# Move the copies of the second expert up-table into `both_rows` out of the four feed-forward relays and into the first PEER layer, as two paced batches on the GpSimd queue

A Trainium2 kernel in raw Bass, reviewed for correctness before it was run.

## The reference

~~~python
import math
import jax, jax.numpy as jnp
from jax import lax
import numpy as np
D_MODEL = 1024
BATCH = 1
SEQ = 256
DEPTH = 2
N_MIXERS = 2
N_HEADS = 16
HEAD_DIM = D_MODEL // N_HEADS
BLOCK_Q = 128
POOL_WINDOWS = (2, 4, 8, 16)
N_POOL_GROUPS = len(POOL_WINDOWS)
POOL_GROUP = D_MODEL // N_POOL_GROUPS
D_FF = 2816
PLE_DIM = 256
EPS = 1e-6
def rms_norm(x, g):
    xf = x.astype(jnp.float32)
    y = xf * lax.rsqrt(jnp.mean(xf * xf, axis=-1, keepdims=True) + EPS)
    return (y * g.astype(jnp.float32)).astype(x.dtype)
def swiglu(h, w_gu, w_down):
    gate, up = jnp.split(h @ w_gu, 2, axis=-1)
    return (jax.nn.silu(gate) * up) @ w_down
def stick_breaking_attention(h, w_qkv, q_gain, k_gain, w_o):
    B, S, _ = h.shape
    q, k, v = jnp.split(h @ w_qkv, 3, axis=-1)
    q = rms_norm(q.reshape(B, S, N_HEADS, HEAD_DIM), q_gain)
    k = rms_norm(k.reshape(B, S, N_HEADS, HEAD_DIM), k_gain)
    v = v.reshape(B, S, N_HEADS, HEAD_DIM)
    q, k, v = (t.transpose(0, 2, 1, 3) for t in (q, k, v))
    scale = 1.0 / math.sqrt(HEAD_DIM)
    outs = []
    for blk in range(S // BLOCK_Q):
        t0 = blk * BLOCK_Q
        t1 = t0 + BLOCK_Q
        qb = q[:, :, t0:t1]
        kb = k[:, :, :t1]
        vb = v[:, :, :t1]
        z = jnp.einsum('bhqd,bhkd->bhqk', qb, kb).astype(jnp.float32) * scale
        qpos = t0 + jnp.arange(BLOCK_Q)
        kpos = jnp.arange(t1)
        causal = kpos[None, :] < qpos[:, None]
        log_stay = jnp.where(causal, jax.nn.log_sigmoid(-z), 0.0)
        log_after = lax.cumsum(log_stay, axis=3, reverse=True) - log_stay
        weights = jnp.where(causal, jnp.exp(jax.nn.log_sigmoid(z) + log_after), 0.0)
        outs.append(jnp.einsum('bhqk,bhkd->bhqd', weights.astype(vb.dtype), vb))
    o = jnp.concatenate(outs, axis=2)
    o = o.transpose(0, 2, 1, 3).reshape(B, S, D_MODEL)
    return o @ w_o
def multiscale_pool_mixer(h, w_in, w_grp, scale):
    B, S, _ = h.shape
    u = (h @ w_in).reshape(B, S, N_POOL_GROUPS, POOL_GROUP)
    uf = u.astype(jnp.float32)
    c = jnp.cumsum(uf, axis=1)
    pos = jnp.arange(S)
    outs = []
    for gi, w in enumerate(POOL_WINDOWS):
        cg = c[:, :, gi]
        cpad = jnp.pad(cg, ((0, 0), (w, 0), (0, 0)))
        wsum = cpad[:, w:] - cpad[:, :S]
        cnt = jnp.minimum(pos + 1, w).astype(jnp.float32)
        outs.append(wsum / cnt[None, :, None] - uf[:, :, gi])
    pooled = jnp.stack(outs, axis=2).astype(h.dtype)
    y = jnp.einsum('bsgc,gcd->bsgd', pooled, w_grp).reshape(B, S, D_MODEL)
    return y * scale
def first_inputs(seed: int = 0) -> dict:
    key = jax.random.key(seed)
    ks = iter(jax.random.split(key, 32))
    n_a = (DEPTH + 1) // 2
    n_b = DEPTH // 2
    f32 = jnp.float32
    def w(shape, fan_in):
        return jax.random.normal(next(ks), shape, f32) * fan_in ** -0.5
    def gain(shape):
        return 1.0 + 0.05 * jax.random.normal(next(ks), shape, f32)
    return {
        "x": jax.random.normal(next(ks), (BATCH, SEQ, D_MODEL), f32),
        "p": jax.random.normal(next(ks), (DEPTH, BATCH, SEQ, PLE_DIM), f32),
        "norm_ffn1": gain((DEPTH, D_MODEL)),
        "w_ffn1_gu": w((DEPTH, D_MODEL, 2 * D_FF), D_MODEL),
        "w_ffn1_down": w((DEPTH, D_FF, D_MODEL), D_FF),
        "norm_mix": gain((DEPTH, D_MODEL)),
        "w_qkv": w((n_a, D_MODEL, 3 * D_MODEL), D_MODEL),
        "q_norm": gain((n_a, HEAD_DIM)),
        "k_norm": gain((n_a, HEAD_DIM)),
        "w_o": w((n_a, D_MODEL, D_MODEL), D_MODEL),
        "w_pool_in": w((n_b, D_MODEL, D_MODEL), D_MODEL),
        "w_pool_grp": w((n_b, N_POOL_GROUPS, POOL_GROUP, POOL_GROUP), POOL_GROUP),
        "pool_scale": gain((n_b, D_MODEL)),
        "norm_ffn2": gain((DEPTH, D_MODEL)),
        "w_ffn2_gu": w((DEPTH, D_MODEL, 2 * D_FF), D_MODEL),
        "w_ffn2_down": w((DEPTH, D_FF, D_MODEL), D_FF),
        "norm_ple": gain((DEPTH, D_MODEL)),
        "w_ple_gate": w((DEPTH, D_MODEL, D_MODEL), D_MODEL),
        "w_ple_proj": w((DEPTH, PLE_DIM, D_MODEL), PLE_DIM),
    }
def first_block(x, p, norm_ffn1, w_ffn1_gu, w_ffn1_down, norm_mix, w_qkv, q_norm,
              k_norm, w_o, w_pool_in, w_pool_grp, pool_scale, norm_ffn2,
              w_ffn2_gu, w_ffn2_down, norm_ple, w_ple_gate, w_ple_proj):
    for i in range(DEPTH):
        x = x + 0.5 * swiglu(rms_norm(x, norm_ffn1[i]), w_ffn1_gu[i], w_ffn1_down[i])
        h = rms_norm(x, norm_mix[i])
        j = i // N_MIXERS
        if i % N_MIXERS == 0:
            mix = stick_breaking_attention(h, w_qkv[j], q_norm[j], k_norm[j], w_o[j])
        else:
            mix = multiscale_pool_mixer(h, w_pool_in[j], w_pool_grp[j], pool_scale[j])
        x = x + mix
        x = x + 0.5 * swiglu(rms_norm(x, norm_ffn2[i]), w_ffn2_gu[i], w_ffn2_down[i])
        gate = jax.nn.sigmoid(rms_norm(x, norm_ple[i]) @ w_ple_gate[i])
        x = x + gate * (p[i] @ w_ple_proj[i])
    return x
CHUNK = 64
Q_BLOCK = 128
ROPE_THETA = 10000.0
LN_EPS = 1e-5
RMS_EPS = 1e-6
DN_ALPHA = (2 * DEPTH) ** 0.25
DN_BETA = (8 * DEPTH) ** -0.25
N_MLA = (DEPTH + 1) // 2
N_DSA = DEPTH // 2
MLA_HEADS = 8
MLA_NOPE = 128
MLA_ROPE = 64
MLA_V = 128
MLA_Q_RANK = 384
MLA_KV_RANK = 256
MLA_IN = MLA_Q_RANK + MLA_KV_RANK + MLA_ROPE
DSA_HEADS = 8
DSA_HEAD_DIM = D_MODEL // DSA_HEADS
IDX_HEADS = 8
IDX_DIM = 64
DSA_TOPK_MAX = 256
DSA_HD = DSA_HEADS * DSA_HEAD_DIM
DSA_IN = 3 * DSA_HD + IDX_HEADS * IDX_DIM + IDX_DIM + IDX_HEADS
PEER_HEADS = 8
PEER_NKEYS = 128
PEER_EXPERTS = PEER_NKEYS * PEER_NKEYS
PEER_QDIM = 256
PEER_TOPK = 16
PEER_TOK_BLOCK = 128
def _normal(key, shape, scale):
    return jax.random.normal(key, shape, jnp.float32) * scale
def _layernorm(x, g, b):
    xf = x.astype(jnp.float32)
    mu = jnp.mean(xf, axis=-1, keepdims=True)
    var = jnp.mean(jnp.square(xf - mu), axis=-1, keepdims=True)
    return ((xf - mu) * lax.rsqrt(var + LN_EPS) * g + b).astype(x.dtype)
def _rmsnorm(x, g):
    xf = x.astype(jnp.float32)
    ms = jnp.mean(jnp.square(xf), axis=-1, keepdims=True)
    return (xf * lax.rsqrt(ms + RMS_EPS) * g).astype(x.dtype)
def _rope_tables(seq, dim):
    inv = ROPE_THETA ** (-jnp.arange(0, dim, 2, dtype=jnp.float32) / dim)
    ang = jnp.arange(seq, dtype=jnp.float32)[:, None] * inv[None, :]
    return jnp.cos(ang), jnp.sin(ang)
def _apply_rope(x, cos, sin):
    x1, x2 = jnp.split(x.astype(jnp.float32), 2, axis=-1)
    c = cos[:, None, :]
    s = sin[:, None, :]
    return jnp.concatenate([x1 * c - x2 * s, x2 * c + x1 * s], axis=-1).astype(x.dtype)
def _chunk_causal_attention(q, k, v, scale):
    B, S, H, Dq = q.shape
    nqb = S // Q_BLOCK
    qb = q.reshape(B, nqb, Q_BLOCK, H, Dq).transpose(1, 0, 2, 3, 4)
    key_chunk = jnp.arange(S) // CHUNK
    def one_block(args):
        q_blk, blk = args
        q_chunk = (blk * Q_BLOCK + jnp.arange(Q_BLOCK)) // CHUNK
        s = jnp.einsum('bqhd,bkhd->bhqk', q_blk, k).astype(jnp.float32) * scale
        mask = key_chunk[None, :] <= q_chunk[:, None]
        s = jnp.where(mask[None, None], s, -jnp.inf)
        p = jax.nn.softmax(s, axis=-1).astype(v.dtype)
        return jnp.einsum('bhqk,bkhd->bqhd', p, v)
    out = lax.map(one_block, (qb, jnp.arange(nqb)))
    return out.transpose(1, 0, 2, 3, 4).reshape(B, S, H, v.shape[-1])
def _mla_mixer(x, w_in, q_norm, kv_norm, w_uq, w_ukv, w_o):
    B, S, _ = x.shape
    cos, sin = _rope_tables(S, MLA_ROPE)
    h = x @ w_in
    cq, ckv, k_rope = jnp.split(h, [MLA_Q_RANK, MLA_Q_RANK + MLA_KV_RANK], axis=-1)
    q = jnp.einsum('bsr,rhd->bshd', _rmsnorm(cq, q_norm), w_uq)
    kv = jnp.einsum('bsr,rhd->bshd', _rmsnorm(ckv, kv_norm), w_ukv)
    q_nope, q_rope = jnp.split(q, [MLA_NOPE], axis=-1)
    k_nope, v = jnp.split(kv, [MLA_NOPE], axis=-1)
    q_rope = _apply_rope(q_rope, cos, sin)
    k_rope = _apply_rope(k_rope[:, :, None, :], cos, sin)
    q = jnp.concatenate([q_nope, q_rope], axis=-1)
    k = jnp.concatenate([k_nope, jnp.broadcast_to(k_rope, (B, S, MLA_HEADS, MLA_ROPE))], axis=-1)
    o = _chunk_causal_attention(q, k, v, (MLA_NOPE + MLA_ROPE) ** -0.5)
    return o.reshape(B, S, MLA_HEADS * MLA_V) @ w_o
def _dsa_mixer(x, w_in, w_o):
    B, S, _ = x.shape
    cos_h, sin_h = _rope_tables(S, DSA_HEAD_DIM)
    cos_i, sin_i = _rope_tables(S, IDX_DIM)
    h = x @ w_in
    o1 = 3 * DSA_HD + IDX_HEADS * IDX_DIM
    q, k, v, q_idx, k_idx, w_idx = jnp.split(
        h, [DSA_HD, 2 * DSA_HD, 3 * DSA_HD, o1, o1 + IDX_DIM], axis=-1)
    q = _apply_rope(q.reshape(B, S, DSA_HEADS, DSA_HEAD_DIM), cos_h, sin_h)
    k = _apply_rope(k.reshape(B, S, DSA_HEADS, DSA_HEAD_DIM), cos_h, sin_h)
    v = v.reshape(B, S, DSA_HEADS, DSA_HEAD_DIM)
    q_idx = _apply_rope(q_idx.reshape(B, S, IDX_HEADS, IDX_DIM), cos_i, sin_i)
    k_idx = _apply_rope(k_idx[:, :, None, :], cos_i, sin_i)[:, :, 0, :]
    w_idx = w_idx * (IDX_HEADS ** -0.5 * IDX_DIM ** -0.5)
    topk = min(DSA_TOPK_MAX, S // 4)
    nqb = S // Q_BLOCK
    key_chunk = jnp.arange(S) // CHUNK
    scale = DSA_HEAD_DIM ** -0.5
    def per_batch(args):
        q_b, k_b, v_b, qi_b, ki_b, wi_b = args
        qb = q_b.reshape(nqb, Q_BLOCK, DSA_HEADS, DSA_HEAD_DIM)
        qib = qi_b.reshape(nqb, Q_BLOCK, IDX_HEADS, IDX_DIM)
        wib = wi_b.reshape(nqb, Q_BLOCK, IDX_HEADS)
        def per_block(bargs):
            q_blk, qi_blk, wi_blk, blk = bargs
            q_chunk = (blk * Q_BLOCK + jnp.arange(Q_BLOCK)) // CHUNK
            logits = jnp.einsum('qhd,kd->qhk', qi_blk, ki_b).astype(jnp.float32)
            idx_score = jnp.einsum('qh,qhk->qk', wi_blk.astype(jnp.float32), jax.nn.relu(logits))
            admissible = key_chunk[None, :] <= q_chunk[:, None]
            idx_score = jnp.where(admissible, idx_score, -jnp.inf)
            _, sel = lax.top_k(idx_score, topk)
            k_sel = k_b[sel]
            v_sel = v_b[sel]
            valid = key_chunk[sel] <= q_chunk[:, None]
            s = jnp.einsum('qhd,qkhd->qhk', q_blk, k_sel).astype(jnp.float32) * scale
            s = jnp.where(valid[:, None, :], s, -jnp.inf)
            p = jax.nn.softmax(s, axis=-1).astype(v_sel.dtype)
            return jnp.einsum('qhk,qkhd->qhd', p, v_sel)
        ob = lax.map(per_block, (qb, qib, wib, jnp.arange(nqb)))
        return ob.reshape(S, DSA_HD)
    o = lax.map(per_batch, (q, k, v, q_idx, k_idx, w_idx))
    return o @ w_o
def _peer(x, w_q, sub_keys, w_down, w_up):
    B, S, D = x.shape
    T = B * S
    xt = x.reshape(T, D)
    q = (xt @ w_q).reshape(T, PEER_HEADS, 2, PEER_QDIM // 2)
    s1 = jnp.einsum('thd,hnd->thn', q[:, :, 0], sub_keys[0]).astype(jnp.float32)
    s2 = jnp.einsum('thd,hnd->thn', q[:, :, 1], sub_keys[1]).astype(jnp.float32)
    v1, i1 = lax.top_k(s1, PEER_TOPK)
    v2, i2 = lax.top_k(s2, PEER_TOPK)
    cand = (v1[..., :, None] + v2[..., None, :]).reshape(T, PEER_HEADS, PEER_TOPK * PEER_TOPK)
    cand_idx = (i1[..., :, None] * PEER_NKEYS + i2[..., None, :]).reshape(
        T, PEER_HEADS, PEER_TOPK * PEER_TOPK)
    best, pos = lax.top_k(cand, PEER_TOPK)
    expert = jnp.take_along_axis(cand_idx, pos, axis=-1)
    gate = jax.nn.softmax(best, axis=-1)
    n_e = PEER_HEADS * PEER_TOPK
    nb = T // PEER_TOK_BLOCK
    xb = xt.reshape(nb, PEER_TOK_BLOCK, D)
    eb = expert.reshape(nb, PEER_TOK_BLOCK, n_e)
    gb = gate.reshape(nb, PEER_TOK_BLOCK, n_e)
    def per_block(args):
        x_blk, e_blk, g_blk = args
        u = w_down[e_blk]
        a = jnp.einsum('td,ted->te', x_blk, u).astype(jnp.float32)
        hg = (jax.nn.gelu(a, approximate=False) * g_blk).astype(w_up.dtype)
        return jnp.einsum('te,ted->td', hg, w_up[e_blk]).astype(x_blk.dtype)
    y = lax.map(per_block, (xb, eb, gb))
    return y.reshape(B, S, D)
def second_inputs(seed: int = 0) -> dict:
    key = jax.random.key(seed)
    ks = jax.random.split(key, 20)
    D = D_MODEL
    return {
        "x": _normal(ks[0], (BATCH, SEQ, D), 1.0),
        "mla_w_in": _normal(ks[1], (N_MLA, D, MLA_IN), D ** -0.5),
        "mla_q_norm": 1.0 + _normal(ks[2], (N_MLA, MLA_Q_RANK), 0.02),
        "mla_kv_norm": 1.0 + _normal(ks[3], (N_MLA, MLA_KV_RANK), 0.02),
        "mla_w_uq": _normal(ks[4], (N_MLA, MLA_Q_RANK, MLA_HEADS, MLA_NOPE + MLA_ROPE), MLA_Q_RANK ** -0.5),
        "mla_w_ukv": _normal(ks[5], (N_MLA, MLA_KV_RANK, MLA_HEADS, MLA_NOPE + MLA_V), MLA_KV_RANK ** -0.5),
        "mla_w_o": _normal(ks[6], (N_MLA, MLA_HEADS * MLA_V, D), DN_BETA * (MLA_HEADS * MLA_V) ** -0.5),
        "dsa_w_in": _normal(ks[7], (N_DSA, D, DSA_IN), D ** -0.5),
        "dsa_w_o": _normal(ks[8], (N_DSA, DSA_HD, D), DN_BETA * DSA_HD ** -0.5),
        "peer_w_q": _normal(ks[9], (DEPTH, D, PEER_HEADS * PEER_QDIM), D ** -0.5),
        "peer_sub_keys": _normal(ks[10], (DEPTH, 2, PEER_HEADS, PEER_NKEYS, PEER_QDIM // 2), (PEER_QDIM // 2) ** -0.5),
        "peer_w_down": _normal(ks[11], (DEPTH, PEER_EXPERTS, D), D ** -0.5),
        "peer_w_up": _normal(ks[12], (DEPTH, PEER_EXPERTS, D), DN_BETA * PEER_HEADS ** -0.5),
        "ln_gain": 1.0 + _normal(ks[13], (DEPTH, 2, D), 0.02),
        "ln_bias": _normal(ks[14], (DEPTH, 2, D), 0.02),
    }
def second_block(x, mla_w_in, mla_q_norm, mla_kv_norm, mla_w_uq, mla_w_ukv, mla_w_o,
              dsa_w_in, dsa_w_o, peer_w_q, peer_sub_keys, peer_w_down, peer_w_up,
              ln_gain, ln_bias):
    for i in range(DEPTH):
        j = i // N_MIXERS
        if i % N_MIXERS == 0:
            m = _mla_mixer(x, mla_w_in[j], mla_q_norm[j], mla_kv_norm[j],
                           mla_w_uq[j], mla_w_ukv[j], mla_w_o[j])
        else:
            m = _dsa_mixer(x, dsa_w_in[j], dsa_w_o[j])
        x = _layernorm(DN_ALPHA * x + m, ln_gain[i, 0], ln_bias[i, 0])
        f = _peer(x, peer_w_q[i], peer_sub_keys[i], peer_w_down[i], peer_w_up[i])
        x = _layernorm(DN_ALPHA * x + f, ln_gain[i, 1], ln_bias[i, 1])
    return x
def setup_inputs(seed=0):
    out = dict(first_inputs(seed))
    for name, value in second_inputs(seed + 1).items():
        if name != "x":
            out[name + "_2"] = value
    return out
def reference(
    x, p, norm_ffn1, w_ffn1_gu, w_ffn1_down, norm_mix, w_qkv, q_norm, k_norm, w_o, w_pool_in,
    w_pool_grp, pool_scale, norm_ffn2, w_ffn2_gu, w_ffn2_down, norm_ple, w_ple_gate, w_ple_proj,
    mla_w_in_2, mla_q_norm_2, mla_kv_norm_2, mla_w_uq_2, mla_w_ukv_2, mla_w_o_2, dsa_w_in_2,
    dsa_w_o_2, peer_w_q_2, peer_sub_keys_2, peer_w_down_2, peer_w_up_2, ln_gain_2, ln_bias_2,
):
    x = first_block(
        x, p, norm_ffn1, w_ffn1_gu, w_ffn1_down, norm_mix, w_qkv, q_norm, k_norm, w_o,
        w_pool_in, w_pool_grp, pool_scale, norm_ffn2, w_ffn2_gu, w_ffn2_down, norm_ple,
        w_ple_gate, w_ple_proj,
    )
    return second_block(
        x, mla_w_in_2, mla_q_norm_2, mla_kv_norm_2, mla_w_uq_2, mla_w_ukv_2, mla_w_o_2,
        dsa_w_in_2, dsa_w_o_2, peer_w_q_2, peer_sub_keys_2, peer_w_down_2, peer_w_up_2,
        ln_gain_2, ln_bias_2,
    )
_drawn_inputs = setup_inputs
def setup_inputs(seed=0):
    import zlib
    import numpy as np
    out = dict(_drawn_inputs(seed))
    spreads = {}
    factors = {'q_norm': 3.008,
     'k_norm': 3.19,
     'norm_ple': 3.528,
     'mla_q_norm_2': 8.0,
     'mla_kv_norm_2': 8.0}
    for name, (base, spread) in spreads.items():
        noise = np.random.default_rng([zlib.crc32(name.encode()), seed]).standard_normal(out[name].shape)
        drawn = base * np.exp(spread * noise) if base else spread * noise
        out[name] = __import__('jax').numpy.asarray(drawn.astype(out[name].dtype))
    for name, factor in factors.items():
        out[name] = (out[name] * factor).astype(out[name].dtype)
    return out
~~~

## The kernel before

This version passed the check below.

Parts that the change does not touch are left out, as marked.

~~~python
import numpy as np
from contextlib import ExitStack, contextmanager
import concourse.bass as bass
from concourse import mybir
F32 = mybir.dt.float32
F32R = mybir.dt.float32r
U32 = mybir.dt.uint32
ALU = mybir.AluOpType
ACT = mybir.ActivationFunctionType
AX_X = mybir.AxisListType.X
P = 128
D = 1024
T = 256
TB = T // P
KD = D // P
DEPTH = 2
D_FF = 2816
FC = D_FF // P
HEADS, HD = 16, 64
WINDOWS = (2, 4, 8, 16)
EPS, LN_EPS = 1e-6, 1e-5
ALPHA = (2 * DEPTH) ** 0.25
Q_RANK, KV_RANK, ROPE = 384, 256, 64
H2 = 8
IDX = 64
KEEP = min(256, T // 4)
NK = 128
K16 = 16
UNIT = 1024
RAW, SPLIT = 6, 4
PAIR = 384
STICK_GROUP = 2
NEG = -1e30
TAKEN = -3e38
TURN = 12
RING = 6
HOT = 4
IDENT, IOTA, HALF, ONE, QG, KG, G_MLA = 0, 128, 256, 257, 258, 259, 260
G_NORM = 265
G_LN = G_NORM + 8 * KD
N_CONST = G_LN + 2 * DEPTH * 2 * KD
ARENA = NK * T
A_Q, A_K, A_V, A_QT, A_KT = 0, 2048, 4096, 6144, 8192
A_STAY, A_LOGW = 10240, 16384
A_LN, A_SOFT = 22528, 25600
A_STICKC = 27136
A_FFN = 24576
A_XN, A_SQ = 28672, 30720
A_POOLC, A_SCALE = 10240, 12288
M_C, M_QR, M_ROT, M_QRT, M_KRD, M_KRT, M_RA, M_RB, M_SM, M_PT, M_ROPE = (
    0, 2048, 3072, 10240, 11264, 11520, 12288, 13312, 16384, 19456, 27136)
S_I, S_IROT, S_IT, S_KID, S_KIT, S_RA, S_RB, S_SM, S_PT, S_QROT, S_KROT, S_IDX, S_ROPE, S_RELU, S_W, S_SEL = (
    12288, 13568, 10240, 11264, 11520, 14592, 16640, 18688, 21760, 24832, 18688, 26880, 27648, 30720,
    31488, 32256)
E_Q, E_SK, E_S = 0, 4096, 28672
X_P0, X_P1, X_CA, X_CB, X_I1, X_I2, X_G = 0, 256, 512, 768, 1024, 1280, 1536
STICK_COLS, ROPE_COLS = PAIR + 2 * P, 768
def unit_plan():
    ffn = 3 * FC
    plan = []
    for i in range(DEPTH):
        plan += [("ffn", ffn)]
        plan += [("qkv", 3 * KD), ("wo", KD)] if i == 0 else [("pool", KD), ("grp", 2)]
        plan += [("ffn", ffn), ("gate", KD), ("ple", 3)]
    plan += [("mla_in", KD), ("mla_qr", 2), ("mla_qn", 3), ("mla_kn", 2), ("mla_v", 2), ("mla_o", KD)]
    plan += [("peer_q", 16), ("down", NK), ("up", NK)]
    plan += [("dsa_in", 4 * KD), ("dsa_o", KD)]
    plan += [("peer_q", 16), ("down", NK), ("up", NK)]
    return plan
SPREAD = 8
PAIRS = 3
POOL_HOT, ACT_HOT = 2, 2
TOPK_STEPS = 14
KEPT_MLA = 3 + 1 + DEPTH + 1
N_UNITS = sum(n for _, n in unit_plan()) + SPLIT
N_UNITS += N_UNITS % RAW
def unit_at(name, n):
    at = 0
    for part, count in unit_plan():
        if part == name:
            if n == 0:
                return at
            n -= 1
        at += count
    raise ValueError(name)
DOWN_1, UP_1 = unit_at("down", 1), unit_at("up", 1)
N_MAIN = DOWN_1
RELAY_IN, RELAY_OUT = 6, 6
A_RELAY_IN, A_RELAY_OUT = 0, 6144
RELAY_PLAN = [2] + [2, 1] * 9 + [1, 2] + [0]
PER_FFN = sum(RELAY_PLAN)
ITEMS = TB * H2
PICKS = ITEMS * K16
ROW_RING, DIAG_RING, GROUP = 9, 8, 2
E_INDEX, E_DIAG, E_ROWS, E_XP = 6144, 6400, 7424, 25856
Q_EARLY = 5
class Tally:
    def __init__(self, eng, start=()):
        self.eng, self.at, self.step, self.i = eng, dict(start), {}, None
    def value(self, sem):
        v = self.at.get(sem.name, 0)
        return v if self.i is None else v + self.step.get(sem.name, 0) * self.i
    def after(self, sem, n=1):
        self.at[sem.name] = self.at.get(sem.name, 0) + n
        return self.value(sem)
    skip = after
    @contextmanager
    def loop(self, turns, steps):
        base = dict(self.at)
        self.step = {s.name: n for s, n in steps}
        with self.eng.Fori(0, turns) as i:
            self.i = i
            yield i
        for name in set(self.at) | set(self.step):
            grew = self.at.get(name, 0) - base.get(name, 0)
            assert grew == self.step.get(name, 0), (name, grew, self.step.get(name, 0))
            self.at[name] = base.get(name, 0) + grew * turns
        self.i, self.step = None, {}
def program(nc, stream, x_in_dram, consts, stickc, poolc, scalec, ropec, lnc, subkeys, out):
    with ExitStack() as ctx:
        base = -(-nc.sbuf_base // 32) * 32
        hots_at = base + 4 * ARENA
        raw_at = hots_at + 4 * 2 * KD * T
        arena = ctx.enter_context(nc.sbuf_tensor("arena", [P, ARENA], F32))
        first_hot = ctx.enter_context(nc.sbuf_tensor("first_hot", [P, HOT, 4, NK], F32))
        second_hot = ctx.enter_context(nc.sbuf_tensor("second_hot", [P, HOT, 4, NK], F32))
        raw = ctx.enter_context(nc.sbuf_tensor("raw", [P, RAW, UNIT], F32))
        def in_place(name, shape, offset):
            return nc.alloc_sbuf_tensor_at(name, shape, F32R, offset=offset)
        act_hi = in_place("act_hi", [P, KD, T], hots_at)
        act_lo = in_place("act_lo", [P, KD, T], hots_at + 4 * KD * T)
        w_lo = in_place("w_lo", [P, RAW, UNIT], raw_at)
        h_hi = in_place("h_hi", [P, 2, T], base + 4 * (A_FFN + 4 * T))
        h_lo = in_place("h_lo", [P, 2, T], base + 4 * (A_FFN + 6 * T))
        def sb(name, shape, dt=F32):
            return ctx.enter_context(nc.sbuf_tensor(name, shape, dt))
        def sem(name):
            return ctx.enter_context(nc.semaphore(name))
        x = sb("x", [P, TB, D])
        w_hi = sb("w_hi", [P, SPLIT, UNIT], F32R)
        cst = sb("cst", [P, N_CONST])
        zero = sb("zero", [1, P], F32R)
        small = sb("small", [P, 96])
        stats = sb("stats", [P, 48])
        pad = sb("pad", [P, 2048])
        hot = sb("hot", [P, 4, T])
        rank = sb("rank", [P, 112])
        rank_u = sb("rank_u", [P, 80], U32)
        ps = ctx.enter_context(nc.psum_tensor("ps", [P, 8, 512], F32))
        landed = [sem(f"landed{s}") for s in range(RAW)]
        hi_done = sem("hi_done")
        lo_done = sem("lo_done")
        unit_used = sem("unit_used")
        x_in, consts_in, stick_in, pool_in, rope_in, ln_in, subkeys_in = (
            sem(n) for n in ("x_in", "consts_in", "stick_in", "pool_in", "rope_in", "ln_in", "subkeys_in"))
        act_step = sem("act_step")
        dve_step = sem("dve_step")
        pool_step = sem("pool_step")
        pool_past = sem("pool_past")
        x_ready = sem("x_ready")
        stat_ready = sem("stat_ready")
        mean_ready = sem("mean_ready")
        var_ready = sem("var_ready")
        rstd_ready = sem("rstd_ready")
        rows_ready = sem("rows_ready")
        turned = sem("turned")
        turned_hi = sem("turned_hi")
        act_ready = sem("act_ready")
        turned_kept = sem("turned_kept")
        acc_kept = sem("acc_kept")
        silu_done = sem("silu_done")
        h_ready = sem("h_ready")
        h_hi_ready = sem("h_hi_ready")
        h_lo_ready = sem("h_lo_ready")
        z_done = sem("z_done")
        ln_done = sem("ln_done")
        soft_done = sem("soft_done")
        z_used = sem("z_used")
        stay_ready = sem("stay_ready")
        c_done = sem("c_done")
        c_used = sem("c_used")
        w_exp = sem("w_exp")
        w_ready = sem("w_ready")
        o_done = sem("o_done")
        o_hi = sem("o_hi")
        i_done = sem("i_done")
        relu_done = sem("relu_done")
        relu_used = sem("relu_used")
        s_done = sem("s_done")
        s_used = sem("s_used")
        max_ready = sem("max_ready")
        e_done = sem("e_done")
        p_ready = sem("p_ready")
        p_turned = sem("p_turned")
        p_kept = sem("p_kept")
        scores_done = sem("scores_done")
        work_kept = sem("work_kept")
        scores_taken = sem("scores_taken")
        best_ready = sem("best_ready")
        gates_exp = sem("gates_exp")
        ranks_ready = sem("ranks_ready")
        hot_ready = sem("hot_ready")
        hot1_done = sem("hot1_done")
        hot2_done = sem("hot2_done")
        hot3_done = sem("hot3_done")
        gates_done = sem("gates_done")
        gates_used = sem("gates_used")
        eh_hi = sem("eh_hi")
        eh_ready = sem("eh_ready")
        out_done = sem("out_done")
        relay_in = [sem(f"relay_in{s}") for s in range(RELAY_IN)]
        relay_out = [sem(f"relay_out{s}") for s in range(RELAY_OUT)]
        relay_turned = sem("relay_turned")
        query_kept = sem("query_kept")
        score_kept = sem("score_kept")
        index_ready = sem("index_ready")
        row_in = [sem(f"row_in{s}") for s in range(ROW_RING)]
        up_copied = sem("up_copied")
        dot_done = sem("dot_done")
        gelu_done = sem("gelu_done")
        weight_ready = sem("weight_ready")
        diag_ready = sem("diag_ready")
        up_used = sem("up_used")
        ident = cst[:, IDENT:IDENT + P]
        iota = cst[:, IOTA:IOTA + P]
        def area(at, n):
            return arena[:, at:at + n]
        def tok(at, n):
            return area(at, TB * n).rearrange("p (b n) -> p b n", b=TB)
        def blk(at, n, w=T):
            return area(at, n * w).rearrange("p (k t) -> p k t", k=n)
        def acc(s, n=D):
            return ps[:, 4 * s:4 * s + 4, :].rearrange("p (b h) c -> p b (h c)", b=TB)[:, :, 0:n]
        diag, sq = tok(A_XN, P), tok(A_SQ, D)
        xT = blk(A_XN, KD)
        q_tok, k_tok, v_tok = tok(A_Q, D), tok(A_K, D), tok(A_V, D)
        qT, kT = blk(A_QT, KD), blk(A_KT, KD)
        silu, prod = blk(A_FFN, 2), blk(A_FFN + 2 * T, 2)
        keep = arena[:, :].rearrange("p (c t) -> p c t", t=T)
        stay, logw = blk(A_STAY, HEADS, PAIR), blk(A_LOGW, HEADS, PAIR)
        sigma = tok(A_Q, D)
        ln_g, ln_b = pad[:, 0:D], pad[:, D:2 * D]
        N_PAIRS = HEADS // 2
        near = pad[:, 0:HOT * 4 * NK].rearrange("p (s n) -> p s n", n=NK)
        both_rows = nc.dram_tensor("both_rows", [NK * NK, 2 * D], F32)
        index = area(E_INDEX, PICKS).bitcast(U32)
        dots, gelus, gates, weights = (hot[:, n, :] for n in range(4))
        diags, row = blk(E_DIAG, DIAG_RING, NK), blk(E_ROWS, ROW_RING, 2 * D)
        def item_units(n):
            u = Q_EARLY + n
            return [] if n % 2 or u >= 2 * H2 else [v for v in (u, u + 1) if v < 2 * H2]
        block = ctx.enter_context(nc.Block())
        @block.sync
        def _(sp):
            sp.dma_start(x[:, :, :], x_in_dram.rearrange("(b p) d -> p b d", b=TB)).then_inc(x_in, 16)
            for u in range(RAW):
                sp.dma_start(raw[:, u, :], stream[u]).then_inc(landed[u], 16)
            with sp.Fori(1, -(-N_MAIN // RAW)) as i:
                for s in range(RAW):
                    sp.wait_ge(unit_used, i * RAW + (s - RAW + 1))
                    sp.dma_start(raw[:, s, :], stream[i * RAW + s]).then_inc(landed[s], 16)
            sp.wait_ge(x_ready, TB * (4 * DEPTH + 2 * DEPTH))
            sp.dma_start(out.rearrange("(b p) d -> p b d", b=TB), x[:, :, :]).then_inc(out_done, 16)
            sp.wait_ge(out_done, 16)
        @block.gpsimd
        def _(pool):
            t = Tally(pool)
            pool.dma_start(cst[:, :], consts).then_inc(consts_in, 16)
            pool.wait_ge(consts_in, 16)
            def power(src, dst, n):
                pool.wait_ge(var_ready, t.after(var_ready))
                pool.tensor_tensor(small[:, dst:dst + n], small[:, src:src + n],
                                   cst[:, HALF:HALF + 1].broadcast_to([P, n]), ALU.pow).then_inc(rstd_ready, 1)
            def norm():
                for b in range(TB):
                    power(b, 16 + b, 1)
            def x_changed():
                pool.wait_ge(x_ready, t.after(x_ready, TB))
            def relay(f):
                first = f * PER_FFN
                def load(n):
                    s = (first + n) % RELAY_IN
                    if n >= RELAY_IN:
                        pool.wait_ge(relay_turned, first + n - RELAY_IN + 1)
                    pool.dma_start(area(A_RELAY_IN + UNIT * s, UNIT),
                                   stream[DOWN_1 + first + n]).then_inc(relay_in[s], 16)
                for n in range(RELAY_IN):
                    load(n)
                for n in range(PER_FFN):
                    s = (first + n) % RELAY_OUT
                    pool.wait_ge(relay_turned, first + n + 1)
                    for a in range(4):
                        rows = both_rows[P * (first + n):P * (first + n) + P, T * a:T * a + T]
                        pool.dma_start(rows.rearrange("(c r) k -> r c k", r=32),
                                       arena[32 * a:32 * a + 32, A_RELAY_OUT + UNIT * s:A_RELAY_OUT + UNIT * s + UNIT]
                                       .rearrange("r (c k) -> r c k", c=4)).then_inc(relay_out[s], 16)
                    pool.dma_start(both_rows[P * (first + n):P * (first + n) + P, D:2 * D],
                                   stream[UP_1 + first + n]).then_inc(up_copied, 16)
                    if n + RELAY_IN < PER_FFN:
                        load(n + RELAY_IN)
                for s in range(RELAY_OUT):
                    pool.wait_ge(relay_out[s], 64 * len(range(s, first + PER_FFN, RELAY_OUT)))
            def gather():
                pool.wait_ge(up_copied, 16 * NK)
                for n in range(ITEMS):
                    pool.wait_ge(index_ready, n + 1)
                    for k in range(K16):
                        p = K16 * n + k
                        if p >= ROW_RING:
                            pool.wait_ge(up_used, p - ROW_RING + 1)
                        at = bass.IndirectOffsetOnAxis(ap=index[:, p:p + 1], axis=0)
                        pool.indirect_dma_start(row[:, p % ROW_RING, :], None, both_rows[:, :],
                                                at).then_inc(row_in[p % ROW_RING], 16)
            def stick_breaking():
                m = area(A_STICKC, PAIR).unsqueeze(1).broadcast_to([P, 2, PAIR])
                soft = blk(A_SOFT, 4, PAIR)
                for p in range(N_PAIRS):
                    pool.wait_ge(soft_done, t.after(soft_done))
                    pool.tensor_tensor(stay[:, 2 * p:2 * p + 2, :], soft[:, 2 * (p % 2):2 * (p % 2) + 2, :], m,
                                       ALU.mult).then_inc(stay_ready, 1)
                for p in range(N_PAIRS):
                    pool.wait_ge(w_exp, t.after(w_exp))
                    w = logw[:, 2 * p:2 * p + 2, :]
                    pool.tensor_tensor(w, w, m, ALU.mult).then_inc(w_ready, 1)
            for i in range(DEPTH):
                norm()
                relay(2 * i)
                x_changed()
                norm()
                if i == 0:
                    pool.dma_start(area(A_STICKC, STICK_COLS), stickc).then_inc(stick_in, 16)
                else:
                    pool.dma_start(area(A_POOLC, 2048), poolc).then_inc(pool_in, 16)
                    pool.dma_start(area(A_SCALE, D), scalec).then_inc(pool_in, 16)
                if i == 0:
                    power(32, 64, 32)
                    power(32, 64, 32)
                    pool.wait_ge(stick_in, t.after(stick_in, 16))
                    stick_breaking()
                x_changed()
                norm()
                relay(2 * i + 1)
                x_changed()
                norm()
                x_changed()
            for i in range(DEPTH):
                at = M_ROPE if i == 0 else S_ROPE
                pool.dma_start(area(at, ROPE_COLS), ropec).then_inc(rope_in, 16)
                pool.dma_start(pad[:, :], lnc[2 * i]).then_inc(ln_in, 16)
                if i == 0:
                    power(0, 16, 4)
                norm()
                x_changed()
                pool.dma_start(area(E_SK, 2048), subkeys[i]).then_inc(subkeys_in, 16)
                if i == 1:
                    gather()
                    pool.dma_start(pad[:, :], lnc[2 * i + 1]).then_inc(ln_in, 16)
                    norm()
                    x_changed()
                    continue
                pool.wait_ge(hot_ready, t.after(hot_ready, 3))
                first = small[:, 80:80 + 4 * HOT]
                def indices(n):
                    pool.tensor_copy(first, hot[:, 0, bass.ds(n * 4 * HOT, 4 * HOT)]).then_inc(pool_step, 1)
                    pool.wait_ge(pool_step, t.after(pool_step))
                    pool.sem_inc(pool_past, 1)
                def one_hots(s):
                    for j in range(POOL_HOT):
                        ins = pool.tensor_scalar(first_hot[:, s, j, :], iota, first[:, 4 * s + j:4 * s + j + 1],
                                                 None, ALU.is_equal)
                    ins.then_inc(hot1_done, 1)
                indices(0)
                for s in range(HOT):
                    one_hots(s)
                with t.loop(T // (4 * HOT) - 1, [(gates_done, HOT), (pool_step, 1), (hot1_done, HOT)]) as n:
                    pool.wait_ge(hot1_done, t.after(hot1_done, HOT))
                    indices(n + 1)
                    for s in range(HOT):
                        pool.wait_ge(gates_done, t.after(gates_done))
                        pool.sem_inc(pool_past, 1)
                        one_hots(s)
                t.skip(gates_done, HOT)
                t.skip(hot1_done, HOT)
                pool.wait_ge(gates_used, t.after(gates_used, T // 4))
                pool.dma_start(pad[:, :], lnc[2 * i + 1]).then_inc(ln_in, 16)
                norm()
                x_changed()
        @block.scalar
        def _(act):
            t = Tally(act, {unit_used.name: -SPLIT})
            units = [0]
            def step(ins):
                ins.then_inc(act_step, 1)
                act.wait_ge(act_step, t.after(act_step))
            def split(n=1):
                for _ in range(n):
                    u = units[0]
                    units[0] += 1
                    act.wait_ge(landed[u % RAW], t.after(landed[u % RAW], 16))
                    free = t.after(unit_used)
                    if u >= SPLIT:
                        act.wait_ge(unit_used, free)
                    act.activation(w_hi[:, u % SPLIT, :], raw[:, u % RAW, :], ACT.Copy).then_inc(hi_done, 1)
            def unit_steps(n):
                return [(landed[s], 16 * n // RAW) for s in range(RAW)] + [(unit_used, n)]
            def squares(pending=0, first=False):
                for b in range(TB):
                    if first:
                        act.wait_ge(x_in, 16)
                    else:
                        act.wait_ge(x_ready, t.after(x_ready))
                    act.activation(sq[:, b, :], x[:, b, :], ACT.Square,
                                   accum_out=small[:, 8 + b:9 + b]).then_inc(stat_ready, 1)
                    if b < pending:
                        split()
            def turned_high(gain=None, banks=4):
                for b in range(banks):
                    act.wait_ge(turned, t.after(turned))
                    if gain is None:
                        ins = act.activation(act_hi[:, 2 * b:2 * b + 2, :], ps[:, 4 + b, :], ACT.Copy)
                    else:
                        for k in (2 * b, 2 * b + 1):
                            ins = act.activation(act_hi[:, k, :], ps[:, 4 + b, (k % 2) * T:(k % 2) * T + T],
                                                 ACT.Copy, scale=cst[:, gain + k:gain + k + 1])
                    ins.then_inc(turned_hi, 1)
            def turned_ln(n):
                for b in range(4):
                    act.wait_ge(turned, t.after(turned))
                    for k in (2 * b, 2 * b + 1):
                        g = G_LN + 2 * KD * n + k
                        ins = act.activation(xT[:, k, :], ps[:, 4 + b, (k % 2) * T:(k % 2) * T + T], ACT.Identity,
                                             scale=cst[:, g:g + 1], bias=cst[:, g + KD:g + KD + 1])
                    step(ins)
                    act.activation(act_hi[:, 2 * b:2 * b + 2, :], xT[:, 2 * b:2 * b + 2, :],
                                   ACT.Copy).then_inc(turned_hi, 1)
            def keep_turned(dst, banks, gain=1.0):
                for n, b in enumerate(banks):
                    act.wait_ge(turned, t.after(turned))
                    act.activation(dst[:, 512 * n:512 * n + 512], ps[:, b, :], ACT.Copy,
                                   scale=gain).then_inc(turned_kept, 1)
            def product_done():
                act.wait_ge(unit_used, t.value(unit_used))
            def keep_acc(dst, s, n=D, func=ACT.Copy):
                product_done()
                for b in range(TB):
                    ins = act.activation(dst[:, b, :], acc(s, n)[:, b, :], func)
                ins.then_inc(acc_kept, 1)
            def norm(g, pending=0, first=False):
                squares(pending, first)
                turned_high(G_NORM + KD * g)
            def ffn():
                def chunk(s, units_after=1):
                    act.wait_ge(unit_used, t.value(unit_used) + units_after)
                    act.activation(silu[:, s, :], ps[:, 4 + s, 0:T], ACT.Silu).then_inc(silu_done, 1)
                    split()
                    act.wait_ge(h_ready, t.after(h_ready))
                    act.activation(h_hi[:, s, :], prod[:, s, :], ACT.Copy).then_inc(h_hi_ready, 1)
                    split(2)
                chunk(0, 2)
                with t.loop(5, [(h_ready, 4)] + unit_steps(12)):
                    for j in range(4):
                        chunk((j + 1) % 2)
                chunk(1)
            def stick_breaking():
                ln = blk(A_LN, 8, PAIR)
                for first in range(0, N_PAIRS, STICK_GROUP):
                    group = range(first, first + STICK_GROUP)
                    for p in group:
                        act.wait_ge(z_done, t.after(z_done))
                        m = ln[:, 2 * (p % 4):2 * (p % 4) + 2, :]
                        step(act.activation(m, ps[:, 2 + 2 * (p % 3):4 + 2 * (p % 3), 0:PAIR], ACT.Abs))
                        ins = act.activation(m, m, ACT.Exp, scale=-1.0)
                    step(ins)
                    for p in group:
                        m = ln[:, 2 * (p % 4):2 * (p % 4) + 2, :]
                        act.activation(m, m, ACT.Ln, bias=cst[:, ONE:ONE + 1]).then_inc(ln_done, 1)
                for p in range(N_PAIRS + 1):
                    if p < N_PAIRS:
                        act.wait_ge(c_used, t.after(c_used))
                        w = logw[:, 2 * p:2 * p + 2, :]
                        act.activation(w, w, ACT.Exp).then_inc(w_exp, 1)
                    if p >= 1:
                        heads_high(p - 1, 4 + (p - 1) % 4)
            def heads_high(k, bank):
                act.wait_ge(o_done, t.after(o_done))
                act.activation(act_hi[:, k, :], ps[:, bank, 0:T], ACT.Copy).then_inc(o_hi, 1)
            def attention(sm_at, pt_at):
                sm, pT = blk(sm_at, H2, PAIR), blk(pt_at, H2, PAIR)
                for n in range(H2 + 2):
                    if n < H2:
                        act.wait_ge(max_ready, t.after(max_ready))
                        for b, (lo, hi) in enumerate(((0, P), (P, PAIR))):
                            ins = act.activation(sm[:, n, lo:hi], sm[:, n, lo:hi], ACT.Exp,
                                                 bias=stats[:, 2 * n + b:2 * n + b + 1],
                                                 accum_out=stats[:, 16 + 2 * n + b:17 + 2 * n + b])
                        ins.then_inc(e_done, 1)
                    if 1 <= n <= H2:
                        act.wait_ge(p_turned, t.after(p_turned))
                        act.activation(pT[:, n - 1, :], ps[:, 4 + (n - 1) % 2, 0:PAIR], ACT.Copy).then_inc(p_kept, 1)
                    if n >= 2:
                        heads_high(n - 2, 6 + n % 2)
            def layer_norm():
                for b in range(TB):
                    act.wait_ge(mean_ready, t.after(mean_ready))
                    act.activation(sq[:, b, :], x[:, b, :], ACT.Square,
                                   bias=small[:, 12 + b:13 + b],
                                   accum_out=small[:, 10 + b:11 + b]).then_inc(stat_ready, 1)
            def gathered():
                used = t.value(unit_used)
                def keep_query(u):
                    act.wait_ge(unit_used, used + u + 1)
                    act.activation(area(E_Q + T * u, T), ps[:, 4 + u % 2, 0:T],
                                   ACT.Copy).then_inc(query_kept, 1)
                def keep_scores(h):
                    act.wait_ge(scores_done, t.after(scores_done))
                    act.activation(area(E_S + 512 * h, 512), ps[:, 6 + h % 2, :], ACT.Copy).then_inc(score_kept, 1)
                def exp_gates(n):
                    act.wait_ge(best_ready, t.after(best_ready))
                    e = gates[:, K16 * n:K16 * n + K16]
                    act.activation(e, e, ACT.Exp, bias=stats[:, n:n + 1],
                                   accum_out=stats[:, 16 + n:17 + n]).then_inc(gates_exp, 1)
                def gelu(g):
                    act.wait_ge(dot_done, GROUP * g + GROUP)
                    c = slice(GROUP * g, GROUP * g + GROUP)
                    act.activation(gelus[:, c], dots[:, c], ACT.Gelu).then_inc(gelu_done, 1)
                def diagonals(g):
                    act.wait_ge(weight_ready, g + 1)
                    for p in range(GROUP * g, GROUP * g + GROUP):
                        if p >= DIAG_RING:
                            act.wait_ge(up_used, p - DIAG_RING + 1)
                        act.activation(diags[:, p % DIAG_RING, :], ident, ACT.Copy,
                                       scale=weights[:, p:p + 1]).then_inc(diag_ready, 1)
                for u in range(Q_EARLY):
                    keep_query(u)
                    if u == 0:
                        split()
                    if u % 2 == 0 and u:
                        keep_scores(u // 2 - 1)
                exp_gates(0)
                for n in range(ITEMS):
                    units = item_units(n)
                    for g in range(K16 // GROUP):
                        gelu(K16 // GROUP * n + g)
                        if n or g:
                            diagonals(K16 // GROUP * n + g - 1)
                        if g in (1, 3) and g // 2 < len(units):
                            split()
                        if n == 0 and g == 3:
                            exp_gates(1)
                        if g == 5:
                            for u in units:
                                keep_query(u)
                        if g == 7 and units:
                            keep_scores(units[0] // 2)
                    if n + 2 < ITEMS:
                        exp_gates(n + 2)
                diagonals(PICKS // GROUP - 1)
            for i in range(DEPTH):
                if i == 0:
                    squares(0, True)
                    split(SPLIT)
                    act.wait_ge(consts_in, 16)
                    turned_high(G_NORM)
                else:
                    norm(4 * i, 2)
                ffn()
# ... lines 567 to 745 left out
        def _(dve):
            t = Tally(dve)
            units = [0]
            relayed = [0]
            def step(ins):
                ins.then_inc(dve_step, 1)
                dve.wait_ge(dve_step, t.after(dve_step))
            def split(n=1):
                for _ in range(n):
                    u = units[0]
                    units[0] += 1
                    dve.wait_ge(hi_done, t.after(hi_done))
                    dve.tensor_tensor(w_lo[:, u % RAW, :], raw[:, u % RAW, :],
# ... lines 759 to 970 left out
            for i in range(DEPTH):
# ... lines 972 to 1124 left out
                def rows_gathered():
# ... lines 1126 to 1183 left out
                    for n in range(ITEMS):
                        units = item_units(n)
                        for k in range(K16):
                            dot(K16 * n + k, n % 2)
# ... lines 1188 to 1194 left out
                            if p % GROUP == GROUP - 1 and p >= GROUP:
                                weigh(p // GROUP - 1)
                            if k in (3, 7) and k // 4 < len(units):
                                split()
                    weigh(PICKS // GROUP - 1)
# ... lines 1200 to 1273 left out
        def _(pe):
            t = Tally(pe)
            units = [0]
            def unit():
                pe.wait_ge(lo_done, t.after(lo_done))
                units[0] += 1
                return units[0] - 1
            def mm3(dst, lhs, rhs, first, last, **kw):
                pe.matmul(dst, lhs[0], rhs[0], start=first, stop=False, **kw)
                pe.matmul(dst, lhs[0], rhs[1], start=False, stop=False, **kw)
                return pe.matmul(dst, lhs[1], rhs[0], start=False, stop=last, **kw)
# ... lines 1285 to 1485 left out
            for i in range(DEPTH):
# ... lines 1487 to 1575 left out
                def rows_gathered():
# ... lines 1577 to 1613 left out
                    for n in range(ITEMS):
                        units = item_units(n)
                        for g in range(K16 // GROUP):
                            if n or g:
                                use_rows(K16 // GROUP * n + g - 1)
                            if g in (1, 3) and g // 2 < len(units):
                                query(units[g // 2])
                            if g == 7 and units:
                                scores(units[0] // 2)
                    use_rows(PICKS // GROUP - 1)
                if i == 1:
# ... lines 1625 to 1686 left out
def _blocks(w):
    return w.reshape(-1, P, w.shape[1])
def _padded(units):
    out = np.zeros(units.shape[:2] + (UNIT,), np.float32)
    out[:, :, :units.shape[2]] = units
    return out
def _heads(w, depth):
# ... lines 1694 to 1743 left out
def _consts(v):
# ... lines 1745 to 1749 left out
    c[:, QG] = np.tile(v["q_norm"][0], 2)
    c[:, KG] = np.tile(v["k_norm"][0], 2)
# ... lines 1752 to 1789 left out
def kernel(**inputs):
# ... lines 1791 to 1795 left out
    arrays = {
        "stream": _stream(v),
        "x": np.ascontiguousarray(v["x"][0]),
        "consts": _consts(v),
# ... lines 1800 to 1808 left out
    args = [nc.dram_tensor(f"in_{name}", a.shape, mybir.dt.from_np(a.dtype), kind="ExternalInput").ap()
            for name, a in arrays.items()]
    out = nc.dram_tensor("out", (T, D), F32, kind="ExternalOutput").ap()
# ... lines 1812 to 1815 left out
~~~

## The change

The 128 copies that fill the right half of `both_rows` with the second layer's up rows were issued inside `relay`, beside the loads and stores of the down table. The change takes them out, so that the relays carry only the down table's traffic. The copies go into the first PEER layer: `COPIES_DOWN = 72` of them before the one-hot work starts and the other 56 after the last gate has been used. A wait on `up_copied` paces `copy_up` so that about two copies are outstanding at a time, and `gather` still waits for all 128.

~~~diff
--- before.py
+++ after.py
@@ -91,8 +91,9 @@
 PER_FFN = sum(RELAY_PLAN)
 ITEMS = TB * H2
 PICKS = ITEMS * K16
 ROW_RING, DIAG_RING, GROUP = 9, 8, 2
+COPIES_DOWN = 72
 E_INDEX, E_DIAG, E_ROWS, E_XP = 6144, 6400, 7424, 25856
 Q_EARLY = 5
 class Tally:
     def __init__(self, eng, start=()):
@@ -293,14 +294,17 @@
                         rows = both_rows[P * (first + n):P * (first + n) + P, T * a:T * a + T]
                         pool.dma_start(rows.rearrange("(c r) k -> r c k", r=32),
                                        arena[32 * a:32 * a + 32, A_RELAY_OUT + UNIT * s:A_RELAY_OUT + UNIT * s + UNIT]
                                        .rearrange("r (c k) -> r c k", c=4)).then_inc(relay_out[s], 16)
-                    pool.dma_start(both_rows[P * (first + n):P * (first + n) + P, D:2 * D],
-                                   stream[UP_1 + first + n]).then_inc(up_copied, 16)
                     if n + RELAY_IN < PER_FFN:
                         load(n + RELAY_IN)
                 for s in range(RELAY_OUT):
                     pool.wait_ge(relay_out[s], 64 * len(range(s, first + PER_FFN, RELAY_OUT)))
+            def copy_up(units):
+                for n in units:
+                    if n >= 2:
+                        pool.wait_ge(up_copied, 16 * (n - 1))
+                    pool.dma_start(both_rows[P * n:P * n + P, D:2 * D], stream[UP_1 + n]).then_inc(up_copied, 16)
             def gather():
                 pool.wait_ge(up_copied, 16 * NK)
                 for n in range(ITEMS):
                     pool.wait_ge(index_ready, n + 1)
@@ -357,8 +361,9 @@
                     pool.dma_start(pad[:, :], lnc[2 * i + 1]).then_inc(ln_in, 16)
                     norm()
                     x_changed()
                     continue
+                copy_up(range(COPIES_DOWN))
                 pool.wait_ge(hot_ready, t.after(hot_ready, 3))
                 first = small[:, 80:80 + 4 * HOT]
                 def indices(n):
                     pool.tensor_copy(first, hot[:, 0, bass.ds(n * 4 * HOT, 4 * HOT)]).then_inc(pool_step, 1)
@@ -382,8 +387,9 @@
                 t.skip(gates_done, HOT)
                 t.skip(hot1_done, HOT)
                 pool.wait_ge(gates_used, t.after(gates_used, T // 4))
                 pool.dma_start(pad[:, :], lnc[2 * i + 1]).then_inc(ln_in, 16)
+                copy_up(range(COPIES_DOWN, NK))
                 norm()
                 x_changed()
         @block.scalar
         def _(act):
~~~

## The check

The check is the build for the chip, then a run in the instruction-level simulator with its race detector on. The run must end, and the outputs must be finite and agree with the reference within bounds. The ways it can end:

A. it passes
B. a data race: two accesses to the same memory (SBUF, PSUM or DRAM) that nothing orders, a PSUM bank conflict among them
C. a semaphore race: a wait that different increments can meet, or an increment or clear that is not ordered with a wait and can change what the wait sees
D. deadlock or hang: instructions wait on each other for ever, whether the build finds the cycle, the simulator stops, or the run times out
E. NaN or inf turns up in an output or on the way
F. wrong values: finite, but they differ from the reference by more than the check allows
G. a read of memory that was never written or still holds another tile's data, or an access out of bounds
H. the build refuses the kernel: no space, an operand or instruction that the hardware rules do not allow, or a check of the builder such as low-precision accumulation
I. the chip stops the program with an error

## The review, before the run

**Count of copies.** `RELAY_PLAN` sums to 2 + 27 + 3 + 0 = 32, so four relays issued 32 × 4 = 128 = `NK` copies before. Now `copy_up(range(COPIES_DOWN))` issues 0..71 and `copy_up(range(COPIES_DOWN, NK))` issues 72..127. Both run only for `i == 0`, because `i == 1` leaves through `continue`. The total is 128 × 16 = 2048, and `pool.wait_ge(up_copied, 16 * NK)` in `gather` needs exactly that. Safe.

**Addresses.** `both_rows[P * n:P * n + P, D:2 * D]` and `stream[UP_1 + n]` for n in 0..127 are the slices the relay used with `first + n`. Shape and dtype are unchanged. Safe.

**DRAM hazards.** Copies write columns D..2D and relay stores write columns 0..D, so the bytes are disjoint. Every relay ends with waits on all `relay_out` slots, before any copy starts. The only reader of the right half is `gather` at `i == 1`, behind the full count. The sync queue only reads `stream`. Safe.

**SBUF and PSUM.** A copy is DRAM to DRAM and touches neither. The `lnc` load into `pad` still follows the `gates_used` wait, as before. Safe.

**Deadlock.** `copy_up` waits only on `up_copied`, which its own earlier DMAs raise. At copy n the wait wants 16(n−1), and n copies worth 16n have been issued, so it is always reachable. At n = 72 it wants 16 × 71 = 1136 of 1152 issued. While Pool stands there, other engines wait for `hot1_done` or `rstd_ready` and are only delayed. Counters such as `hot_ready` only grow, so a late Pool wait is harmless. Safe.

**Tally.** `up_copied` is counted by hand on both sides, outside `t.loop`, so the loop's step assertions do not see it. Safe.

**The pacing wait.** This is the place that deserves the least trust:

`if n >= 2: pool.wait_ge(up_copied, 16 * (n - 1))`

Copies 0 and 1 go out with no wait between them, both with `.then_inc(up_copied, 16)`. Copy 2 then waits for 16. Either copy's completion can supply that 16, or a mixture of both, since each SDMA engine posts its own +1.

For later n, copies 0..n−1 have been issued and the threshold is one DMA short of their total. The wait can pass with copy n−2 finished, with copy n−1 finished, or with parts of each. With partial completions it does not even prove that all copies up to n−2 have landed. Nothing orders the two. The Trainium skill's page "DMA: Bandwidth & Descriptors" says that DMAs on one queue do not complete in issue order, and asks for one semaphore per in-flight slot, not one per stream.

No data depends on this intermediate wait, since it is only a throttle and the final wait takes the full count. The values in `both_rows` would therefore be right. A detector that judges the semaphore itself would still object: the increments that meet the wait are not determined.

The surrounding visible code avoids the pattern. `landed[s]`, `relay_in[s]` and `row_in[s]` keep one DMA in flight per semaphore. `relay_out[s]` has four DMAs, but the visible waits take all of them in multiples of 64. The old `up_copied` had many DMAs in flight, but its only visible wait was for the complete total. The new line is the only visible wait for part of what is in flight.

What could save it is a simulator that treats DMAs from one Pool queue as completing in order. No line of the kernel supplies that order.

**Numerics.** Unchanged.

Chances: A 21%, B 3%, C 71%, D 2%, E 0.5%, F 0.5%, G 0.5%, H 1%, I 0.5%.

Forecast: C

## The result

The version failed with a semaphore race.

~~~text
SemaphoreRace: Pool (I-1125) waits for semaphore $196 up_copied >= 16, which can be met by Pool (I-1122) (incremented it to 16) and also by Pool (I-1123) (incremented it to 32): on hardware the wait may pass after either.
~~~

## The repair

A later version passed the same check. Against the failing version:

~~~diff
--- before.py
+++ after.py
@@ -210,19 +210,19 @@
         eh_ready = sem("eh_ready")
         out_done = sem("out_done")
         relay_in = [sem(f"relay_in{s}") for s in range(RELAY_IN)]
         relay_out = [sem(f"relay_out{s}") for s in range(RELAY_OUT)]
         relay_turned = sem("relay_turned")
         query_kept = sem("query_kept")
         score_kept = sem("score_kept")
         index_ready = sem("index_ready")
         row_in = [sem(f"row_in{s}") for s in range(ROW_RING)]
-        up_copied = sem("up_copied")
+        up_copied = [sem(f"up_copied{s}") for s in range(2)]
         dot_done = sem("dot_done")
         gelu_done = sem("gelu_done")
         weight_ready = sem("weight_ready")
         diag_ready = sem("diag_ready")
         up_used = sem("up_used")
         ident = cst[:, IDENT:IDENT + P]
         iota = cst[:, IOTA:IOTA + P]
         def area(at, n):
             return arena[:, at:at + n]
@@ -296,22 +296,23 @@
                                        arena[32 * a:32 * a + 32, A_RELAY_OUT + UNIT * s:A_RELAY_OUT + UNIT * s + UNIT]
                                        .rearrange("r (c k) -> r c k", c=4)).then_inc(relay_out[s], 16)
                     if n + RELAY_IN < PER_FFN:
                         load(n + RELAY_IN)
                 for s in range(RELAY_OUT):
                     pool.wait_ge(relay_out[s], 64 * len(range(s, first + PER_FFN, RELAY_OUT)))
             def copy_up(units):
                 for n in units:
                     if n >= 2:
-                        pool.wait_ge(up_copied, 16 * (n - 1))
-                    pool.dma_start(both_rows[P * n:P * n + P, D:2 * D], stream[UP_1 + n]).then_inc(up_copied, 16)
+                        pool.wait_ge(up_copied[n % 2], 16 * (n // 2))
+                    pool.dma_start(both_rows[P * n:P * n + P, D:2 * D], stream[UP_1 + n]).then_inc(up_copied[n % 2], 16)
             def gather():
-                pool.wait_ge(up_copied, 16 * NK)
+                for s in range(2):
+                    pool.wait_ge(up_copied[s], 16 * NK // 2)
                 for n in range(ITEMS):
                     pool.wait_ge(index_ready, n + 1)
                     for k in range(K16):
                         p = K16 * n + k
                         if p >= ROW_RING:
                             pool.wait_ge(up_used, p - ROW_RING + 1)
                         at = bass.IndirectOffsetOnAxis(ap=index[:, p:p + 1], axis=0)
                         pool.indirect_dma_start(row[:, p % ROW_RING, :], None, both_rows[:, :],
                                                 at).then_inc(row_in[p % ROW_RING], 16)
~~~

## Why

**The fault.** `copy_up` puts every copy on one semaphore and waits for less than the total it has issued:

`if n >= 2: pool.wait_ge(up_copied, 16 * (n - 1))`

followed by a `dma_start` ending in `.then_inc(up_copied, 16)`.

**How the message arises.** The first call is `copy_up(range(COPIES_DOWN))`.

1. Copies n = 0 and n = 1 skip the wait and are issued one after the other. Both raise `up_copied` by 16.
2. At n = 2 the wait asks for 16 × (2 − 1) = 16. No other trip gives that threshold, so this is the reported wait for `up_copied >= 16`.
3. Two DMAs have been issued, 32 increments in all, and nothing orders their completions. Either copy can supply the 16.

The two increments that the tool lists, to 16 and to 32, are therefore those of copies 0 and 1. In its run the copies finished in that order, but it reports that on hardware the wait may pass after either.

The form repeats. Before copy n, 16n has been issued and 16(n − 1) is asked for, always one copy short. By this arithmetic the later trips are open to the same complaint, but the run stopped at the first.

The version before the change could also have several copies in flight on `up_copied`, since no printed wait on `up_copied` paced them. Its only wait on it in the printed code was `pool.wait_ge(up_copied, 16 * NK)` in `gather`. All 128 copies supply 128 × 16 = 2048, so that wait can be met only when all have landed. The full count was sound, and the new intermediate wait was not.

**The repair.** It makes `up_copied` a list of two semaphores and gives copy n the one numbered `n % 2`. The wait becomes:

`pool.wait_ge(up_copied[n % 2], 16 * (n // 2))`

Before copy n, exactly n // 2 copies of the same parity have been issued. The threshold is thus everything issued on that semaphore, and the wait has one meaning: copy n − 2 and all earlier copies of its parity have landed. The next increment of that semaphore comes only from copy n, which is issued after the wait, so one copy at most is in flight per semaphore.

The second batch keeps the order. At n = 72 the wait asks for 16 × 36 = 576 on semaphore 0, and the even copies 0 to 70 number 36.

`gather` now waits on both semaphores for `16 * NK // 2`, which is 1024. Each parity has 64 copies, and 64 × 16 = 1024, so the final wait still covers all 128.

Every line of the repair belongs to it. The wait, the increment and the list of two remove the race, and the change in `gather` follows from the split. This is a cure and not a silencing: the pacing remains and now bounds the copies in flight at two. The old wait bounded only the sum of missing increments, which could be spread over several copies.

**What is not settled.** No run shows which later trip the checker would have named next, nor whether the stricter pacing of the repair cost time.

## On a chip

Wrong values are not expected on a chip: no data depends on the intermediate wait, and `gather` reads `both_rows` only after the full count, so the loss is a throttle that may pass early. This rests on the code, and on the Trainium skill's page "DMA: Bandwidth & Descriptors", which says that increments of two DMAs sharing a semaphore can fill each other's count; no chip run is shown. The same pattern guarding a buffer could let stale data be read.

## The review in hindsight

The forecast was right, and the message matches the trip that the review worked out: "Copies 0 and 1 go out with no wait between them", then "Copy 2 then waits for 16. Either copy's completion can supply that 16". The deciding step was to compare the threshold with the total issued, one DMA short for every n, instead of stopping at the finding that no data depends on the wait.

Separating the sound final wait from the unsound partial one also explained why the older version, in which several copies could be in flight on the same semaphore, had passed. The one escape that the review left open, a simulator that takes the completions of one queue as ordered, is closed by the run.

## What to carry to other kernels

When a change adds a wait on a DMA semaphore, compare its threshold with everything issued on that semaphore so far. If it is less than the total and more than earlier waits already guarantee, DMAs in flight can meet the wait in more than one way, even when they come from one queue. One way to pace a window of k DMAs, used here with k = 2, is k semaphores taken in turn, each waited for in full before its next DMA. A wait that only throttles is judged like any other, so correct data does not excuse it.
